# A change to a kernel

A Trainium2 kernel in raw Bass. Each change is traced through the code before it is run; then its result is given, and at the end why.

## The inputs

From the reference program:

~~~python
D_MODEL = 1024
BATCH = 1
SEQ = 512
DEPTH = 2
CHUNK = 64
N_MIXERS = 2
HEAD_DIM_GDN = 128
N_HEADS_GDN = D_MODEL // HEAD_DIM_GDN
GDN_DIM = N_HEADS_GDN * HEAD_DIM_GDN
CONV_K = 4
HEAD_DIM_FOX = 64
N_HEADS_FOX = D_MODEL // HEAD_DIM_FOX
FOX_DIM = N_HEADS_FOX * HEAD_DIM_FOX
Q_BLOCK = 128
N_GROUPS = 4
EXPERTS_PER_GROUP = 8
TOP_K = 2
D_EXPERT = D_MODEL // 4
EPS = 1e-6
kernel_name = 'hybrid_gdn_fox_hmoe_adaln'
_drawn_inputs = setup_inputs
def setup_inputs(seed: int = 0) -> dict:
    key = jax.random.key(seed)
    ks = jax.random.split(key, 24)
    nrm = lambda k, shape, s: jax.random.normal(k, shape, jnp.float32) * s
    n_a = (DEPTH + 1) // N_MIXERS
    n_b = DEPTH // N_MIXERS
    gdn_in = 4 * GDN_DIM + 2 * N_HEADS_GDN
    fox_in = 4 * FOX_DIM + N_HEADS_FOX
    dt = jnp.exp(jax.random.uniform(ks[7], (n_a, N_HEADS_GDN), jnp.float32,
                                    minval=math.log(1e-3), maxval=math.log(1e-1)))
    return {
        'x': nrm(ks[0], (BATCH, SEQ, D_MODEL), 1.0),
        'c': nrm(ks[1], (BATCH, D_MODEL), 1.0),
        'ada_w': nrm(ks[2], (DEPTH, D_MODEL, 6 * D_MODEL), 0.5 * D_MODEL ** -0.5),
        'ada_b': nrm(ks[3], (DEPTH, 6 * D_MODEL), 0.02),
        'gdn_w_in': nrm(ks[4], (n_a, D_MODEL, gdn_in), D_MODEL ** -0.5),
        'gdn_conv': nrm(ks[5], (n_a, CONV_K, 3 * GDN_DIM), CONV_K ** -0.5),
        'gdn_a_log': jnp.log(jax.random.uniform(ks[6], (n_a, N_HEADS_GDN), jnp.float32, minval=1.0, maxval=16.0)),
        'gdn_dt_bias': dt + jnp.log(-jnp.expm1(-dt)),
        'gdn_norm': 1.0 + nrm(ks[8], (n_a, HEAD_DIM_GDN), 0.02),
        'gdn_w_out': nrm(ks[9], (n_a, GDN_DIM, D_MODEL), GDN_DIM ** -0.5),
        'fox_w_in': nrm(ks[10], (n_b, D_MODEL, fox_in), D_MODEL ** -0.5),
        'fox_b_f': 3.0 + nrm(ks[11], (n_b, N_HEADS_FOX), 0.5),
        'fox_q_norm': 1.0 + nrm(ks[12], (n_b, HEAD_DIM_FOX), 0.02),
        'fox_k_norm': 1.0 + nrm(ks[13], (n_b, HEAD_DIM_FOX), 0.02),
        'fox_w_out': nrm(ks[14], (n_b, FOX_DIM, D_MODEL), FOX_DIM ** -0.5),
        'moe_w_group': nrm(ks[15], (DEPTH, D_MODEL, N_GROUPS), D_MODEL ** -0.5),
        'moe_b_group': nrm(ks[16], (DEPTH, N_GROUPS), 0.01),
        'moe_w_router': nrm(ks[17], (DEPTH, D_MODEL, N_GROUPS * EXPERTS_PER_GROUP), D_MODEL ** -0.5),
        'moe_b_router': nrm(ks[18], (DEPTH, N_GROUPS * EXPERTS_PER_GROUP), 0.01),
        'moe_w_gate_up': nrm(ks[19], (DEPTH, N_GROUPS, EXPERTS_PER_GROUP, D_MODEL, 2 * D_EXPERT), D_MODEL ** -0.5),
        'moe_w_down': nrm(ks[20], (DEPTH, N_GROUPS, EXPERTS_PER_GROUP, D_EXPERT, D_MODEL), D_EXPERT ** -0.5),
        'final_norm': 1.0 + nrm(ks[21], (D_MODEL,), 0.02),
    }
def setup_inputs(seed=0):
    import zlib
    import numpy as np
    out = dict(_drawn_inputs(seed))
    spreads = {}
    factors = {'gdn_norm': 6.449,
     'fox_b_f': 21.624,
     'fox_q_norm': 33.433,
     'fox_k_norm': 30.823,
     'moe_b_group': 30.096,
     'moe_b_router': 26.563,
     'final_norm': 7.515}
    for name, (base, spread) in spreads.items():
        noise = np.random.default_rng([zlib.crc32(name.encode()), seed]).standard_normal(out[name].shape)
        drawn = base * np.exp(spread * noise) if base else spread * noise
        out[name] = __import__('jax').numpy.asarray(drawn.astype(out[name].dtype))
    for name, factor in factors.items():
        out[name] = (out[name] * factor).astype(out[name].dtype)
    return out
~~~

## The kernel

This version passes the check below. Parts that the changes do not touch are left out, as marked.

~~~python
from contextlib import ExitStack
import numpy as np
import concourse.bass as bass
from concourse import mybir
F32 = mybir.dt.float32
F32R = mybir.dt.float32r
I32 = mybir.dt.int32
ALU = mybir.AluOpType
ACT = mybir.ActivationFunctionType
AX_X = mybir.AxisListType.X
P = 128
T, D = 512, 1024
NT, KD = T // P, D // P
# ... lines 14 to 23 left out
ADA_HEADS = 5
# ... lines 25 to 61 left out
def ds(i, n):
    return bass.ds(i, n)
class Link:
    def __init__(self, eng, sem, passed=None):
        self.eng, self.sem, self.base, self.k, self.passed = eng, sem, 0, 0, passed
# ... lines 67 to 83 left out
def build(nc, x, rows, ada_w, ada_b, gdn_w, gdn_ab, gdn_a_log, gdn_dt_bias, gdn_w_out,
          fox_w, fox_f, fox_b_f, fox_w_out, moe_rout_w, moe_rout_b, moe_w_gate_up, moe_w_down, final_norm, out):
    ctx = ExitStack()
    with ctx:
# ... lines 88 to 93 left out
        def sem(name):
            return ctx.enter_context(nc.semaphore(name))
# ... lines 96 to 123 left out
        before = sb("before", [P, P])
# ... lines 125 to 174 left out
        OT = cv(KD, T)
        after_ot = cv.at
        cv = Carve(after_ot)
        hrow = [cv(D) for _ in range(2)]
        sq_junk = cv(D)
        ymul = cv(512)
        def first_item(a):
            rows_of = lambda slot: Wr[:, slot].rearrange("p k n -> p (k n)")
            return (rows_of(1), rows_of(3), arena, Dr[:].rearrange("p s n -> p (s n)"))[a // 2][:, (a % 2) * 2048:(a % 2) * 2048 + 2048]
        cv = Carve(after_ot)
        cin = [cv(T + CONV - 1) for _ in range(2)]
        cv.at += 2
        qkv_at = cv.at
        qkv = [cv(T) for _ in range(3)]
        q_and_k = arena[:, qkv_at:qkv_at + 2 * T].rearrange("p (m t) -> p m t", m=2)
        sqq = cv(T)
        egB, dT = cv(T), cv(T)
        qg, qkT, aT, Xi = cv(T), cv(T), cv(T), cv(T)
        vb, kwn, kdec_k = cv(T), cv(T), cv(T)
        XiT, Pp = cv(T), cv(T)
        nt = [None] + [cv(T) for _ in range(LEVELS - 1)]
        vnew = cv(2, P)
        S = cv(P)
# ... lines 198 to 204 stand in the diff
        qkr = [cv(T) for _ in range(2)]
        sqr = [cv(T) for _ in range(2)]
        vT, eg, sgate, qh, kh = (cv(T) for _ in range(5))
        vS = cv(NT, P)
        cbS = cv(2, T)
        offs = [0, 128, 384, 768]
        cbT = [cv(1280) for _ in range(2)]
        sS = [cv(T) for _ in range(2)]
        pS = [cv(T) for _ in range(2)]
        pT = [cv(T) for _ in range(2)]
        cumn = cv(T)
        lf, tf1, tf2 = pS[0][:, 0:NT * 2 * H], sS[0][:, 0:NT * 2 * H], sS[1][:, 0:NT * 2 * H]
        mx, nmx, rsum = cv(8), cv(8), cv(8)
        rinv = cv(8)
        cv = Carve(7680)
        xg = [cv(D // 2) for _ in range(4)]
        xgT = [cv(4, P) for _ in range(2)]
        sg = [cv(P) for _ in range(2)]
        ac = [cv(P) for _ in range(2)]
        acT = [cv(P) for _ in range(2)]
        yo = [cv(512) for _ in range(2)]
        place = cv(2 * NT, P)
        tables_at = cv.at
# ... lines 228 to 242 left out
        both = cv((NT + 1) * NE)
# ... lines 244 to 278 left out
        PS = [ctx.enter_context(nc.psum_tensor(f"PS{i}", [P, 512], F32)) for i in range(8)]
# ... lines 280 to 290 left out
        ada_part, first_rows_ok = sem("ada_part"), sem("first_rows_ok")
        h_mod, ab_ps = sem("h_mod"), sem("ab_ps")
        ada_ps, ada_rowok = sem("ada_ps"), sem("ada_rowok")
        ada_out = sems("ada_out", 2)
        bc_in = sem("bc_in")
        gate_in = sem("gate_in")
        mix_w = sems("mix_w", 2)
        moe_w = sems("moe_w", 4) + [ada_in[0]]
        moe_w_from = (0, 0, 0, 0, 16 * 6 * ADA_HEADS)
        moe_d = sems("moe_d", 2) + [small_in, small2_in, ada_in[1]]
        moe_d_from = (0, 0, 16 * 4, 16 * 6, 16 * 4 * ADA_HEADS)
        n_rs, n_h, n_tr, n_ta, n_tb = sem("n_rs"), sem("n_h"), sem("n_tr"), sem("n_ta"), sem("n_tb")
        h_hi, h_lo = sem("h_hi"), sem("h_lo")
        w_hi, w_lo, w_lo_pool = sem("w_hi"), sem("w_lo"), sem("w_lo_pool")
        x_out = sem("x_out")
        proj_ps = sem("proj_ps")
        ev_pj = sem("ev_pj")
        conv_ok = sem("conv_ok")
        sq_ok = sem("sq_ok")
        decay_ps, decay_act, decay_dve = sem("decay_ps"), sem("decay_act"), sem("decay_dve")
        row_ok, gb_ps = sem("row_ok"), sem("gb_ps")
        rk_ok = sem("rk_ok")
        diff_ok, dT_ok, egb_ok = sem("diff_ok"), sem("dT_ok"), sem("egb_ok")
        qg_ok = sem("qg_ok")
# ... lines 315 to 321 stand in the diff
        fs_ps, fr_ok, qkh_ok = sem("fs_ps"), sem("fr_ok"), sem("qkh_ok")
        sqr_ok = sem("sqr_ok")
        vt_ps, vs_ok, sgt_ok = sem("vt_ps"), sem("vs_ok"), sem("sgt_ok")
        cum_out, cb_in, cbt_ok = sem("cum_out"), sem("cb_in"), sem("cbt_ok")
        sc_ps, sc_ok, pr_ok, pn_ok, pt_ps, pt_ok, pv_ps = (sem(n) for n in ("sc_ps", "sc_ok", "pr_ok", "pn_ok", "pt_ps", "pt_ok", "pv_ps"))
        on_ok = sem("on_ok")
        r_ps, r_e, r_both, r_rank, r_pos, idx_ok = (sem(n) for n in ("r_ps", "r_e", "r_both", "r_rank", "r_pos", "idx_ok"))
        hr_out = sems("hr_out", 2)
        y_in = ada_first
        slots_ps = sem("slots_ps")
        fin_ok = sem("fin_ok")
        M = {n: sem(f"moe_{n}") for n in ("xt_ps", "xt", "gu_ps", "sg", "ac", "at_ps", "at", "dn_ps", "yo", "cp_g", "cp_s")}
        M["xg"] = sems("moe_xg", 4)
        M["y"] = sems("moe_y", 2)
        M["done"] = sem("moe_done")
        more_free = sem("more_free")
        more_pe, more_dve, more_act = sem("more_pe"), sem("more_dve"), sem("more_act")
        more_cp = sems("more_cp", 2)
        more_xg = [sems(f"more_xg{i}_", 2) for i in range(2)]
        more_up, more_down, more_y = sems("more_up", 2), sems("more_down", 2), sems("more_y", 2)
        block = ctx.enter_context(nc.Block())
        t4 = lambda ap: ap.rearrange("p (n j) -> p n j", n=NT)
        over = lambda ap: ap.unsqueeze(2).to_broadcast([P, NT, P])
        @block.sync
        def _(sp):
# ... lines 347 to 353 left out
            def section_loads(w, h, slot, s):
                load(Wr[:, slot].rearrange("p k n -> p (k n)"), w[ds(h, 1)].rearrange("a p n -> p (a n)"), s)
# ... lines 356 to 373 left out
            def expert_load(i, e, slot):
                load(up_rows[slot], moe_w_gate_up[i, ds(e, 1)].rearrange("a p n -> p (a n)"), moe_w[slot])
            def down_load(i, e, slot):
                load(down_w[slot], moe_w_down[i, ds(e, 1)].rearrange("a p n -> p (a n)"), moe_d[slot])
            def ada_loads(d, parts):
                for r in parts:
# ... lines 380 to 385 left out
                    if r % 4 == 0:
                        if item < 4:
                            sp.wait_ge(first_rows_ok, 2)
                        else:
                            sp.wait_ge(ada_rowok, item - 3)
# ... lines 391 to 437 left out
            def experts(i):
# ... lines 439 to 485 left out
                def pair_of(j):
                    return [sp.value_load(item_i[0:1, ds(j * 2 + u, 1)], min_val=0, max_val=NE - 1) for u in range(2)]
                def up_more(e, u):
                    load(more_rows[u], moe_w_gate_up[i, ds(e, 1)].rearrange("a p n -> p (a n)"), more_up[u])
                def down_more(e, u):
                    load(Dr[:, u, :], moe_w_down[i, ds(e, 1)].rearrange("a p n -> p (a n)"), more_down[u])
# ... lines 492 to 530 left out
            def bias_rows(p):
                after(sp, cbt_ok, p * 2)
                load(cbS.rearrange("p a t -> p (a t)"),
                     cum_rows[ds(p * 2, 2), :].rearrange("a t -> (a t)").partition_broadcast(P), cb_in)
# ... lines 535 to 556 left out
        def _(pe):
            pairs = [0, 0]
            mm = nc.tensor.matmul
            tr = nc.tensor.transpose
            def tile(ap, n):
                return ap[:, n * P:n * P + P]
            def half_tile(ap, n):
                return ap[:, n * (P // 2):n * (P // 2) + P // 2]
            def busy(products):
                for _ in range(products):
                    mm(PS[7][:], ident[:], negmask[:, 0:4, :].rearrange("p l j -> p (l j)"), start=True, stop=True)
# ... lines 568 to 578 left out
            def narrow(phase, tiles, w, width):
                for n in tiles:
# ... lines 581 to 583 left out
                    for k in range(KD):
                        last = mm(PS[6][:, n * width:(n + 1) * width], tile(hT[:, k, :], n), w[:, k, :],
# ... lines 586 to 590 left out
            def quarters(bank, w, q):
                for kk in range(2):
                    for j in range(4):
                        last = mm(bank[32 * j:32 * j + 32, 0:ADA_W], cact[:, 2 * q + kk:2 * q + kk + 1].to_broadcast([P, 32]),
# ... lines 595 to 606 left out
            for i in range(2):
                for kk in range(2):
                    at = (2 * i + kk) * 4
                    last = mm(PS[1][:, at:at + 4], ada_acc[:, i, kk * P:kk * P + P], ident[:, 0:P:32], start=True, stop=True)
            last.then_inc(ada_ps, 1)
            for k in range(KD):
                pe.wait_ge(h_mod, k + 1)
                for n in range(NT):
                    last = mm(PS[6][:, n * 2 * H:(n + 1) * 2 * H], tile(hT[:, k, :], n), abW[:, k, :],
                              start=(k == 0 and n == 0), stop=(k == KD - 1 and n == NT - 1))
                last.then_inc(ab_ps, 1)
            def mm3(out_ap, a_hi, a_lo, b_hi, b_lo, k):
                mm(out_ap, a_hi, b_hi, start=(k == 0), stop=False)
                mm(out_ap, a_hi, b_lo, start=False, stop=False)
                return mm(out_ap, a_lo, b_hi, start=False, stop=(k == KD - 1))
# ... lines 622 to 640 left out
            mm(PS[5][:, 0:32], upto[:], la, start=True, stop=True)
            mm(PS[5][:, 32:64], ones[:], la, start=True, stop=True).then_inc(decay_ps, 1)
# ... lines 643 to 653 left out
            def front(d):
                pe.wait_ge(row_ok, d + 1)
                after(pe, ada_rowok, ada_stored(d))
                for n in range(NT):
                    last = mm(tile(PS[2], n), lah[:, n:n + 1].to_broadcast([P, P]), upto[:], start=True, stop=True)
                last.then_inc(gb_ps, 1)
                pe.wait_ge(sq_ok, d * 2 + 1)
                for n in range(NT):
                    last = tr(tile(PS[3], n), tile(qkv[1], n), ident[:])
                last.then_inc(k_ps, 1)
                for n in range(NT):
                    last = mm(PS[4 + n // 2][:, (n % 2) * 256:(n % 2) * 256 + 256].rearrange("p (m t) -> p m t", m=2),
                              tile(qkv[1], n), q_and_k[:, :, n * P:n * P + P], start=True, stop=True)
                    if n % 2 == 1:
                        last.then_inc(kq_ps, 1)
            def delta(d, fill, par, more=True):
                with_ada = not isinstance(d, int) or d < ADA_HEADS
                fill(0, 7)
                pe.wait_ge(xt_ok, d + 1)
                after(pe, ro_ok, d)
                for n in range(NT):
                    last = tr(tile(PS[6], n), tile(XiT, n), ident[:])
                last.then_inc(x1_ps, 1)
                fill(7, 9)
                for l in range(1, LEVELS):
# ... lines 679 to 685 left out
                    for n in range(NT):
                        cols_p = P if l < LEVELS - 1 else P // 2
                        last = mm(PS[4][:, n * P:n * P + cols_p], tile(nt[l], n), Xi[:, n * P:n * P + cols_p], start=True, stop=True)
                    last.then_inc(p_ps, 1)
                    fill(7 + 2 * l, 8 + 2 * l)
                    if with_ada:
                        ada_parts(d, (None, (0, 1), (2,), (3,), (4,), (5,), (6, 7))[l])
                    if l == 2:
                        pe.wait_ge(kd_ok, d + 1)
                        pe.wait_ge(sq_ok, d * 2 + 2)
                        for n in range(NT):
                            last = tr(tile(PS[3], n), tile(qkv[2], n), ident[:])
                        last.then_inc(v_ps, 1)
                    if l > 1:
                        pe.wait_ge(lv_ok, lv - 2)
                    pe.wait_ge(p_ok, d * 6 + l)
                    if l < LEVELS - 1:
                        for n in range(NT):
                            last = mm(packed(half_tile(PS[5], n), l), tile(XiT, n), half_of(tile(Pp, n), l, 0), start=True, stop=True)
                        last.then_inc(lv_ps, 1)
                    for n in range(NT):
                        if l < LEVELS - 1:
                            last = mm(packed(half_tile(PS[6], n), l), tile(Pp, n), half_of(tile(XiT, n), l, 1), start=True, stop=True)
                        else:
                            last = mm(half_tile(PS[6], n)[0:P // 2], Pp[:, n * P:n * P + P // 2], XiT[:, n * P + P // 2:n * P + P],
# ... lines 711 to 737 stand in the diff
                        last = mm(PS[6][:, 0:P], tile(kdec_k, n), vnew[:, n % 2, :], start=True, stop=True)
# ... lines 739 to 745 stand in the diff
                mm(PS[6][:], ones[:], osq, start=True, stop=True).then_inc(sso_ps, 1)
            def out_part(layer, w_sem, ready, fills):
                def fill(a, b):
                    for f in range(2 * (KD - 1) * a // fills, 2 * (KD - 1) * b // fills):
                        u, k = f // (KD - 1), f % (KD - 1)
                        if f == 0:
                            pe.wait_ge(ready, H - 2)
                            pe.wait_ge(w_sem[0], (layer + 1) * MIX_W)
                            out_banks_free(layer, 1)
                        if f == KD - 1:
                            out_banks_free(layer, 0)
                        if f == KD - 2:
                            pe.wait_ge(ready, H - 1)
                        mm(PS[u][:], tile(OT[:, k, :], u), Wr[:, 0, k, :], start=(k == 0), stop=False)
                return fill
            def out_banks_free(layer, less):
                pe.wait_ge(ev_pj if layer == 0 else fev, 4 * H - less)
            project(0, 0, KD, 4 * KD)
            front(0)
            def step(s, slot):
                delta(s - 1, lambda a, b: project(s, slot, a, b), 1 - slot)
            step(1, 1)
            for j in range(2):
# ... lines 769 to 773 left out
            def out_projection(layer, w_sem, ready, ready_n):
                pe.wait_ge(modq_in, 32 * (layer + 1))
                for k in range(KD):
                    last = mm(PS[3][:, 0:NG + NE], modq[:, layer, 0, k:k + 1].to_broadcast([P, P]), routW[:, layer, k, :],
# ... lines 778 to 781 left out
                for nh in range(2):
                    pe.wait_ge(w_sem[nh], (layer + 1) * MIX_W)
                    for n in range(NT):
# ... lines 785 to 787 left out
                        for k in range(KD - 1 if u < 2 else 0, KD):
                            last = mm(PS[u % 2][:], tile(OT[:, k, :], n), Wr[:, nh, k, :], start=(k == 0), stop=(k == KD - 1))
# ... lines 790 to 805 left out
            def experts(i):
# ... lines 807 to 810 left out
                mm(PS[4][:, 0:(NT + 1) * NE], before[:], both, start=True, stop=False)
                for a in range(NT):
                    last = mm(PS[4][:, (a + 1) * NE:(NT + 1) * NE], ones[:],
                              both[:, a * NE:(a + 1) * NE].unsqueeze(1).to_broadcast([P, NT - a, NE]), start=False, stop=(a == NT - 1))
                last.then_inc(r_rank, 1)
                def slot_products(part, c0, c1, cols_of):
                    pe.wait_ge(r_pos, 5 * i + (2 if part == 1 else 2 + part))
                    for u in range(2 * NT):
                        if part == 1 and u == NT:
                            pe.wait_ge(r_pos, 5 * i + 3)
                        last = mm(PS[5][:, 256 + c0:256 + c1], place[:, u, :], cols_of[:, u, 0:c1 - c0], start=(u == 0), stop=(u == 2 * NT - 1))
# ... lines 822 to 829 left out
                def gate_up_parts(out_bank, rows_t, w):
                    for k in range(KD):
                        at = rows_t[:, k % 4, C * (k // 4):C * (k // 4) + C]
                        for g in range(2):
                            last = mm(out_bank[C * g:C * g + C, 0:DE], at, w[:, k, g * DE:g * DE + DE], start=(k == 0), stop=(k == KD - 1))
                    return last
                def down_parts(out_bank, act_t, w):
                    for k in range(2):
                        for g in range(2):
                            last = mm(out_bank[C * g:C * g + C, :], act_t[:, C * k:C * k + C],
                                      w[:, k * D + g * 512:k * D + g * 512 + 512], start=(k == 0), stop=(k == 1))
                    return last
                def gate_up_two(out_bank, rows_t, ws):
                    for k in range(KD):
                        for g in range(2):
                            for b in range(2):
                                at = C * (k // 4) + 32 * b
                                last = mm(out_bank[C * g + 32 * b:C * g + 32 * b + 32, 0:DE], rows_t[:, k % 4, at:at + 32],
                                          ws[b][:, k, g * DE:g * DE + DE], start=(k == 0), stop=(k == KD - 1))
                    return last
                def down_two(out_bank, act_t, ws):
                    for k in range(2):
                        for g in range(2):
                            for b in range(2):
                                at = C * k + 32 * b
                                last = mm(out_bank[C * g + 32 * b:C * g + 32 * b + 32, :], act_t[:, at:at + 32],
# ... lines 856 to 942 left out
            def gate_sums():
                pe.wait_ge(decay_dve, 6)
                w16 = 2 * H
                for n in range(NT):
                    for a in range(n + 1):
                        last = mm(tile(PS[5], n)[0:w16, :], lf[:, a * w16:(a + 1) * w16], (upto if a == n else ones)[:],
# ... lines 949 to 963 left out
            def attend(p, fill):
                for m in range(2):
                    bank = PS[7 - 2 * m]
                    pe.wait_ge(sqr_ok, p * 2 + (m + 1))
                    mm(bank[:], halves_r[:], sqr_hi[:, m, :], start=True, stop=False)
                    mm(bank[:], halves_r[:], sqr_lo[:, m, :], start=False, stop=True).then_inc(fs_ps, 1)
                fill(0, 2)
# ... lines 971 to 974 left out
                fill(2, 7)
                def scores(qt):
# ... lines 977 to 981 left out
                    for a in range(2):
                        mm(PS[2 + a][:, 0:w], tile(qh, qt)[64 * a:64 * a + 64, :], kh[64 * a:64 * a + 64, 0:w],
                           start=True, stop=True).then_inc(sc_ps, 1)
                scores(0)
                for qt in range(NT):
                    fill(*((7, 10), (12, 16), (18, 21), (24, 28))[qt])
# ... lines 988 to 1001 left out
                    fill(*((10, 12), (16, 18), (21, 24), (28, 32))[qt])
# ... lines 1003 to 1005 left out
                    for n in range(qt + 1):
                        for a in range(2):
                            last = mm(tile(PS[6], qt)[64 * a:64 * a + 64, :], vS[:, n, 64 * a:64 * a + 64], tile(pT[a], n),
# ... lines 1009 to 1011 left out
            for k in range(KD + 2):
                if k < KD:
                    mm(PS[6][:, (NT - 1) * 2 * H:NT * 2 * H], tile(hT[:, k, :], NT - 1), fW[:, k, :],
# ... lines 1015 to 1031 left out
        def _(act):
# ... lines 1033 to 1036 left out
            def cp(dst, src):
                return nc.scalar.copy(dst, src)
# ... lines 1039 to 1044 left out
            def weights_hi(slot, pieces):
                for k in pieces:
                    cp(Whi[:, slot * KD + k, :], Wr[:, slot, k, :]).then_inc(w_hi, 1)
            def h_parts(phase):
# ... lines 1049 to 1053 left out
                for k in range(KD):
                    cp(hHi[:, k, :], hT[:, k, :]).then_inc(h_hi, 1)
# ... lines 1056 to 1071 left out
            def take_tile(phase, n):
# ... lines 1073 to 1079 left out
                cp(hT[:, 0:4, n * P:n * P + P], PS[2 + 2 * (n % 2)][:].rearrange("p (k j) -> p k j", k=4)).then_inc(n_ta, 1)
# ... lines 1081 to 1095 left out
            for k in range(KD):
                act.wait_ge(h_mod, k + 1)
                cp(hHi[:, k, :], hT[:, k, :]).then_inc(h_hi, 1)
# ... lines 1099 to 1103 left out
            link(A(t_ab2, t_ab2, ACT.Ln, bias=one_ap))
            A(beta, beta, ACT.Exp, scale=-1.0).then_inc(decay_act, 1)
            act.wait_ge(decay_dve, 3)
            link(A(nbeg, gc, ACT.Exp))
            link(A(kdecay, kdecay, ACT.Exp))
            A(egl, egl, ACT.Exp).then_inc(decay_act, 1)
            def take_product(s, m):
                act.wait_ge(proj_ps, s * 4 + (m + 1))
                if m == 2:
                    act.wait_ge(conv_ok, s * 3 + 1)
                else:
                    after(act, conv_ok, s * 3 + (-1 if m == 1 else 0))
                cp(cin[m % 2][:, CONV - 1:], PS[m % 2][:]).then_inc(ev_pj, 1)
            def delta(d, s, take, par, w_n=None):
                act.wait_ge(k_ps, d + 1)
                for n in range(NT):
                    ins = A(aT[:, n * P:n * P + P], PS[3][:, n * P:n * P + P], ACT.Square, accum_out=ssk[:, n:n + 1])
                link(ins)
                link(A(lnk, ssk, ACT.Ln, bias=eps_ap))
                A(rk, lnk, ACT.Exp, scale=-0.5)
                A(irk, lnk, ACT.Exp, scale=0.5).then_inc(rk_ok, 1)
                act.wait_ge(diff_ok, d + 1)
                A(dT, dT, ACT.Exp).then_inc(dT_ok, 1)
                A(egB, PS[2][:], ACT.Exp).then_inc(egb_ok, 1)
# ... lines 1128 to 1133 stand in the diff
                cp(Xi, PS[6][:]).then_inc(x1_ok, 1)
                for l in range(1, LEVELS):
                    act.wait_ge(p_ps, d * 6 + l)
                    if l < LEVELS - 1:
                        cp(Pp, PS[4][:]).then_inc(p_ok, 1)
                    else:
                        cp(half_of(Pp, l, 0), half_of(PS[4][:], l, 0)).then_inc(p_ok, 1)
                    if l == 4:
                        take(1)
                    if w_n is not None:
                        if l == 1:
                            act.wait_ge(mix_w[par], w_n * 16)
# ... lines 1146 to 1158 stand in the diff
                log_exp_tables()
            def head_norm(d):
                act.wait_ge(sso_ps, d + 1)
                link(A(rB, PS[6][:], ACT.Ln, bias=eps_c[:, 2:3], scale=1.0 / P))
                A(rB, rB, ACT.Exp, scale=-0.5).then_inc(ro_ok, 1)
            def take_gate(d, par):
                act.wait_ge(proj_ps, d * 4 + 4)
                cp(gate_s[par], PS[1][:]).then_inc(ev_pj, 1)
            def silus(s, gate, n):
                if n == 0 and s is not None:
                    act.wait_ge(conv_ok, s * 3 + 2)
                    A(qkv[1], qkv[1], ACT.Silu)
                if n == 1 and s is not None:
                    A(qkv[0], qkv[0], ACT.Silu).then_inc(sq_ok, 1)
                if n == 2 and gate is not None:
                    A(gate, gate, ACT.Silu)
                if n == 3 and s is not None:
                    act.wait_ge(conv_ok, s * 3 + 3)
                    A(qkv[2], qkv[2], ACT.Silu).then_inc(sq_ok, 1)
            def ada_item(d, i):
                if not isinstance(d, int) or d < ADA_HEADS:
                    act.wait_ge(ada_rowok, d * 2 + (i + 1))
                    act.dma_start(ada_rows[ds(d * 2 + (2 + i), 1)].rearrange("a j c -> (a j) c"), ada_acc[0:97:32, i, :]).then_inc(ada_out[i], 16)
            def step(s, slot, w_n=None):
# ... lines 1183 to 1199 left out
            def experts(i):
# ... lines 1201 to 1211 left out
                def act_turned(e, u):
# ... lines 1213 to 1215 left out
                    cp(acT[u], PS[4][:, 0:P]).then_inc(m["at"], 1)
# ... lines 1217 to 1238 left out
                with act.If(n_p > 0):
                    with act.Fori(0, n_p) as j:
# ... lines 1241 to 1244 left out
                        for u in range(2):
                            act.wait_ge(more_pe, jj * 8 + (13 + 2 * u))
                            cp(acT[u], PS[4][:, 0:P]).then_inc(more_act, 1)
# ... lines 1248 to 1257 left out
            def take_pair(p, m):
                act.wait_ge(fpj_ps, p * 4 + (m + 1))
                if m < 2:
# ... lines 1261 to 1264 left out
                    ins = cp(qkr[m], PS[m][:])
                elif m == 2:
                    after(act, vt_ps, p)
                    ins = cp(vT, PS[0][:])
# ... lines 1269 to 1272 left out
            def attend(p, take, par, w_n=None):
# ... lines 1274 to 1279 left out
                cp(vS.rearrange("p n c -> p (n c)"), PS[4][:]).then_inc(vs_ok, 1)
                if w_n is not None:
                    act.wait_ge(mix_w[par], MIX_W + w_n * 16)
                for qt in range(NT):
# ... lines 1284 to 1290 left out
                    if qt == 0:
                        take(0)
                    if w_n is not None:
                        weights_hi(par, (2 * qt,))
                    for a in range(2):
# ... lines 1296 to 1299 left out
                        cp(pT[a][:, 0:w], PS[4 + a][:, 0:w]).then_inc(pt_ok, 1)
                    if qt > 0:
                        take(qt)
# ... lines 1303 to 1323 left out
        def _(dve):
            pairs = [0, 0]
            TT, TS, STT = nc.vector.tensor_tensor, nc.vector.tensor_scalar, nc.vector.scalar_tensor_tensor
# ... lines 1327 to 1345 left out
            def h_tile(phase, n):
# ... lines 1347 to 1352 left out
                link(STT(out=hrow[n % 2], in0=X[:, n, :], scalar=rstd[:, n:n + 1], in1=scaleB, op0=ALU.mult, op1=ALU.mult))
# ... lines 1354 to 1397 left out
            link(STT(out=la, in0=t_ab, scalar=0.0, in1=t_ab2, op0=ALU.max, op1=ALU.add))
# ... lines 1399 to 1407 left out
            TS(nbeg, nbeg, -1.0, None, ALU.mult).then_inc(decay_dve, 1)
            dve.wait_ge(decay_dve, 4)
            def hcol(ap, d):
                return over(ap[:, ds(d * NT, NT)])
            def conv(s, m, taps_now=range(CONV)):
                src = cin[m % 2]
                for j in taps_now:
                    tap = taps[:, j * 3 + m:j * 3 + m + 1]
                    if j == 0:
                        dve.wait_ge(row_ok, s + 1)
                        dve.wait_ge(ev_pj, s * 4 + (m + 1))
                        link(TS(qkv[m], src[:, 0:T], tap, None, ALU.mult))
                    else:
                        ins = STT(out=qkv[m], in0=src[:, j:j + T], scalar=tap, in1=qkv[m], op0=ALU.mult, op1=ALU.add)
# ... lines 1422 to 1425 left out
            def exponents(d):
                dve.wait_ge(gb_ps, d + 1)
                for n in range(NT):
                    cs = slice(n * P, n * P + P)
                    ins = STT(out=dT[:, cs], in0=PS[2][:, cs], scalar=gc[:, ds(d * NT + n, 1)], in1=negtri[:],
                              op0=ALU.subtract, op1=ALU.add)
                ins.then_inc(diff_ok, 1)
            def ada_item(d, i):
                dve.wait_ge(ada_part, d * ADA_PER_HEAD + 4 * (i + 1))
                after(dve, ada_out[i], d * 16)
                TT(ada_acc[:, i, :], (PS[2], PS[7])[i][:, 0:ADA_W], ada_bias[:, i, :], ALU.add).then_inc(ada_rowok, 1)
            def head_out(d, par):
                dve.wait_ge(ro_ok, d + 1)
                link(STT(out=rB, in0=PS[7][:], scalar=cols[:, 104:105], in1=rB, op0=ALU.mult, op1=ALU.mult))
                TT(OT[:, ds(d, 1), :].rearrange("p a t -> p (a t)"), rB, gate_s[par], ALU.mult).then_inc(ot_ok, 1)
            def delta(d, s, par, split=True):
                product = lambda n, m: PS[4 + n // 2][:, (n % 2) * 256 + m * P:(n % 2) * 256 + m * P + P]
                dve.wait_ge(rk_ok, d + 1)
                TT(kdk, rk, kdecay[:, ds(d * NT, NT)], ALU.mult)
                link(TT(rb, rk, beta[:, ds(d * NT, NT)], ALU.mult))
                link(TT(bj, rb, rk, ALU.mult))
                dve.wait_ge(dT_ok, d + 1)
                dve.wait_ge(kq_ps, d * 2 + 2)
                for n in range(NT):
                    cs = slice(n * P, n * P + P)
                    ins = STT(out=aT[:, cs], in0=product(n, 1), scalar=bj[:, n:n + 1], in1=dT[:, cs], op0=ALU.mult, op1=ALU.mult)
                ins.then_inc(at_ok, 1)
                dve.wait_ge(at_ok, d + 1)
                link(TT(t4(XiT), t4(aT), negmask[:, 0:1, :].to_broadcast([P, NT, P]), ALU.mult))
                TT(t4(XiT), t4(XiT), ident[:].unsqueeze(1).to_broadcast([P, NT, P]), ALU.add).then_inc(xt_ok, 1)
                for n in range(NT):
                    cs = slice(n * P, n * P + P)
                    ins = STT(out=qkT[:, cs], in0=product(n, 0), scalar=rk[:, n:n + 1], in1=dT[:, cs], op0=ALU.mult, op1=ALU.mult)
# ... lines 1459 to 1465 stand in the diff
                for l in range(1, LEVELS):
                    lv = d * (2 * LEVELS - 3) + 2 * l
                    if l < LEVELS - 1:
                        dve.wait_ge(lv_ps, lv - 1)
                        TT(half_of(Xi, l, 0), half_of(Xi, l, 0), packed(PS[5][:, 0:T // 2], l), ALU.add).then_inc(lv_ok, 1)
                    dve.wait_ge(lv_ps, lv if l < LEVELS - 1 else lv - 1)
                    rows_p = slice(0, P if l < LEVELS - 1 else P // 2)
                    TT(half_of(XiT, l, 1)[rows_p], half_of(XiT, l, 1)[rows_p], packed(PS[6][:, 0:T // 2], l)[rows_p],
                       ALU.add).then_inc(lv_ok, 1)
                    if l in (3, 6) and (not isinstance(d, int) or d < ADA_HEADS):
                        ada_item(d, l // 3 - 1)
                    if l == 2:
                        dve.wait_ge(v_ps, d + 1)
                        TT(t4(vb), t4(PS[3][:]), over(irk), ALU.mult).then_inc(vb_ok, 1)
                    for k in PIECES[l] if split else ():
                        dve.wait_ge(w_hi, d * KD + (2 * KD + k + 1))
                        at = ds((d % 2) * KD + k, 1)
                        TT(Wlo[:, at, :], Wr[:, 0:2].rearrange("p s k n -> p (s k) n")[:, at, :], Whi[:, at, :],
                           ALU.subtract).then_inc(w_lo, 1)
                    if s is not None and l in (2, 3):
                        conv(s, 0, (2 * l - 4, 2 * l - 3))
                    if s is not None and l in (5, 6):
                        conv(s, 1, (2 * l - 10, 2 * l - 9))
                for n in range(NT - 1):
                    dve.wait_ge(s_ps, d * 3 + (n + 1))
                    if n == 0:
                        cpv(S, PS[6][:, 0:P]).then_inc(s_ok, 1)
                    else:
# ... lines 1494 to 1499 stand in the diff
                TT(osq, osq, sqq, ALU.add).then_inc(osum_ok, 1)
                if s is not None:
                    exponents(s)
            for m in range(3):
                conv(0, m)
            exponents(0)
            delta(0, 1, 0)
            for j in range(2):
                delta(j * 2 + 1, j * 2 + 2, 1)
                delta(j * 2 + 2, j * 2 + 3, 0)
            delta(H - 3, H - 2, 1)
            delta(H - 2, H - 1, 0, split=False)
            delta(H - 1, None, 1, split=False)
            head_out(H - 1, 1)
            def out_projection(layer):
                phase = 2 * layer + 1
                dve.wait_ge(modq_in, 32 * (layer + 1))
                link(TS(modq[:, layer, 1, :], modq[:, layer, 1, :], 1.0, None, ALU.add))
                dve.wait_ge(slots_ps, 4 * layer + 1)
                TT(routB[:, layer, :], routB[:, layer, :], PS[3][:, 0:NG + NE], ALU.add)
                for k in range(KD):
                    ins = TS(routW[:, layer, k, :], routW[:, layer, k, :], modq[:, layer, 1, k:k + 1], None, ALU.mult)
                ins.then_inc(r_pos, 1)
                dve.wait_ge(x_in, 16 * (layer + 2))
                dve.wait_ge(gate_in, 48 * layer + 16)
                for u in range(2 * NT):
                    nh, n = u // NT, u % NT
                    cs = slice(nh * 512, nh * 512 + 512)
# ... lines 1528 to 1530 left out
                    link(TT(ymul, PS[u % 2][:], gateB[:, cs], ALU.mult))
                    TT(X[:, n, cs], X[:, n, cs], ymul, ALU.add).then_inc(wo_ok, 1)
# ... lines 1533 to 1542 left out
            def route(i):
# ... lines 1544 to 1548 left out
                for n in range(NT):
                    ins = STT(out=lg[:, n, :], in0=PS[6][:, n * (NG + NE):(n + 1) * (NG + NE)], scalar=rstd[:, n:n + 1], in1=routB[:, i, :],
# ... lines 1551 to 1553 left out
                def first_max(src, w, mval, onehot, scratch):
                    link(red(mval, src, AX_X, ALU.max))
                    link(TT(scratch, src, b4(mval, w), ALU.is_equal))
                    link(STT(out=scratch, in0=scratch, scalar=-1000.0, in1=iot(w), op0=ALU.mult, op1=ALU.add))
# ... lines 1558 to 1566 left out
                link(STT(out=el8, in0=o1, scalar=4 * NEG, in1=el8, op0=ALU.mult, op1=ALU.add))
# ... lines 1568 to 1584 left out
                link(STT(out=key, in0=cnt, scalar=float(NE), in1=iota_e[:], op0=ALU.mult, op1=ALU.subtract))
# ... lines 1586 to 1607 left out
            def by_rows(i):
# ... lines 1609 to 1613 left out
                link(STT(out=order_s, in0=rank_e, scalar=own[:], in1=iota_e[:], op0=ALU.is_equal, op1=ALU.mult))
# ... lines 1615 to 1628 left out
            def blocks_of(slots, n):
# ... lines 1630 to 1632 left out
                link(STT(out=pos_m, in0=pos_b, scalar=-float(C), in1=slots, op0=ALU.mult, op1=ALU.add))
# ... lines 1634 to 1640 left out
            def item_rows():
# ... lines 1642 to 1646 left out
                link(STT(out=slot_p, in0=over_p, scalar=float(C * NI), in1=slot_p, op0=ALU.mult, op1=ALU.add))
                blocks_of(slot_p, NI + 1)
            def rows_over():
# ... lines 1650 to 1655 left out
                for b in range(1, NB):
                    link(STT(out=over_n, in0=over_r, scalar=b * C + 0.5, in1=over_n, op0=ALU.is_gt, op1=ALU.add))
            def more_places():
# ... lines 1659 to 1662 left out
                link(STT(out=more_at, in0=before_n, scalar=float(C), in1=cap, op0=ALU.mult, op1=ALU.subtract))
# ... lines 1664 to 1666 left out
                link(STT(out=slot_p, in0=over_p, scalar=float(NO_ROW), in1=slot_p, op0=ALU.mult, op1=ALU.add))
                link(TS(slot_p, slot_p, -float(NO_ROW), None, ALU.add))
            def more_items():
# ... lines 1670 to 1672 left out
                link(STT(out=item_s, in0=item_d, scalar=-0.5, in1=item_s, op0=ALU.is_gt, op1=ALU.mult))
# ... lines 1674 to 1683 left out
            def slot_table(part, c0, c1):
                cs = slice(c0, c1)
                made = PS[5][:, 256 + c0:256 + c1]
                dve.wait_ge(slots_ps, part)
                link(TS(slot_t[:, cs], made, 0.5, float(NO_ROW), ALU.is_lt, ALU.mult))
                link(STT(out=slot_f[:, cs], in0=made, scalar=half_m1[:], in1=slot_t[:, cs], op0=ALU.add, op1=ALU.add))
                cpv(slot_i[:, cs], slot_f[:, cs])
                link(TS(slot_t[:, cs], slot_f[:, cs], 2 * T - 0.5, float(-2 * T), ALU.is_ge, ALU.mult))
                TT(slot_g[:, cs], slot_f[:, cs], slot_t[:, cs], ALU.add).then_inc(idx_ok, 1)
# ... lines 1693 to 1772 left out
            def combine(i):
# ... lines 1774 to 1779 left out
                for n in range(NT):
                    dve.wait_ge(y_in[n], 32 * (i + 2))
                    link(STT(out=X[:, n, :], in0=Y[0][:, n, :], scalar=w1[:, n:n + 1], in1=X[:, n, :], op0=ALU.mult, op1=ALU.add))
                    STT(out=X[:, n, :], in0=Y[1][:, n, :], scalar=w2[:, n:n + 1], in1=X[:, n, :], op0=ALU.mult, op1=ALU.add).then_inc(wo_ok, 1)
# ... lines 1784 to 1786 left out
            def finish_tile(phase, n):
                if phase < 4:
                    take_tile(phase, n)
                else:
                    dve.wait_ge(n_rs, 4 * phase + n + 1)
                    STT(out=X[:, n, :], in0=X[:, n, :], scalar=rstd[:, n:n + 1], in1=shiftB, op0=ALU.mult, op1=ALU.mult).then_inc(fin_ok, 1)
# ... lines 1793 to 1802 left out
            STT(out=lf, in0=tf1, scalar=0.0, in1=tf2, op0=ALU.min, op1=ALU.subtract).then_inc(decay_dve, 1)
# ... lines 1804 to 1808 left out
            def attend(p, more=True):
                dve.wait_ge(fr_ok, p * 2 + 1)
                STT(out=qh, in0=qkr[0], scalar=cols[:, 105:106], in1=sqr[0], op0=ALU.mult, op1=ALU.mult).then_inc(qkh_ok, 1)
                dve.wait_ge(fr_ok, p * 2 + 2)
                STT(out=kh, in0=qkr[1], scalar=cols[:, 106:107], in1=sqr[1], op0=ALU.mult, op1=ALU.mult).then_inc(qkh_ok, 1)
# ... lines 1814 to 1838 left out
                TT(OT[:, ds(p, 1), :].rearrange("p a t -> p (a t)"), PS[6][:], sgate, ALU.mult).then_inc(on_ok, 1)
# ... lines 1840 to 1852 left out
        def _(pool):
# ... lines 1854 to 1862 left out
            sel(out=ident[:], in_=ident[:], pattern=[[-1, P]], compare_op=ALU.not_equal, fill=1.0, base=0, channel_multiplier=1)
            sel(out=upto[:], in_=ones[:], pattern=[[1, P]], compare_op=ALU.is_ge, fill=0.0, base=0, channel_multiplier=-1).then_inc(consts, 1)
            sel(out=before[:], in_=ones[:], pattern=[[1, P]], compare_op=ALU.is_ge, fill=0.0, base=-1, channel_multiplier=-1)
# ... lines 1866 to 1887 left out
            def weights_lo(slot, n, pieces=range(KD)):
                for k in pieces:
                    pool.wait_ge(w_hi, n + (k + 1))
                    at = ds(slot * KD + k, 1)
# ... lines 1892 to 1899 left out
            def head_rows(s):
# ... lines 1901 to 1904 left out
                g.tensor_copy(taps[:].unsqueeze(2), cols[:, 0:3 * CONV * KD].rearrange("p (c h) -> p c h", h=KD)[:, :, ds(s, 1)])
                g.tensor_copy(lah, la[:, ds(s * NT, NT)]).then_inc(row_ok, 1)
            def delta(d, s, par):
# ... lines 1908 to 1911 left out
                for l in range(1, LEVELS):
                    g.tensor_tensor(t4(nt[l]), t4(aT), negmask[:, l:l + 1, :].to_broadcast([P, NT, P]), ALU.mult).then_inc(nt_ok, 1)
# ... lines 1914 to 1921 left out
            def experts(i):
# ... lines 1923 to 1940 left out
                def take(e, u):
                    if isinstance(e, int):
                        gather(u, slot_g[:, e:e + 1], m["xg"][u])
                        return
                    g.tensor_copy(gidx_i[:, u, :], slot_g[:, ds(e, 1)]).then_inc(m["cp_g"], 1)
                    pool.wait_ge(m["cp_g"], e + (i * (NI - 8) - 7))
                    passed()
                    gather(u, gidx_i[:, u, :], m["xg"][u])
                def take_again(e, q):
                    pool.wait_ge(m["xt_ps"], e + (B + 1))
                    passed()
                    take(e + 4, q)
                def put(e, q, y_n):
# ... lines 1954 to 1957 left out
                    g.tensor_copy(sidx[:, u, :], slot_i[:, ds(e, 1)]).then_inc(m["cp_s"], 1)
# ... lines 1959 to 1962 left out
                for e in range(4):
                    take(e, e)
# ... lines 1965 to 1977 left out
                def gather_more(j, u):
                    g.tensor_copy(gidx_i[:, u, :], slot_g[:, ds(j * 2 + (u + NI), 1)]).then_inc(more_cp[i], 1)
                def scatter_more(j, u):
                    g.tensor_copy(sidx[:, 2 + u, :], slot_i[:, ds(j * 2 + (u + NI), 1)]).then_inc(more_cp[i], 1)
# ... lines 1982 to 2031 left out
            def attend(p, split=True):
# ... lines 2033 to 2035 left out
                for a in range(2):
                    for qt in range(NT):
                        w = (qt + 1) * P
                        last = g.affine_select(out=cbT[a][:, offs[qt]:offs[qt] + w], in_=cbS[:, a, 0:w], pattern=[[-1, w]],
                                               compare_op=ALU.is_ge, fill=NEG, base=qt * P, channel_multiplier=1)
# ... lines 2041 to 2098 left out
~~~

## The check

Each version is built for the chip and then run in the instruction-level simulator with its race detector on. The run must end, and the outputs must be finite and agree with the reference within bounds. A version can fail by a data race, a semaphore race, a deadlock, NaN or inf, wrong values, a read of memory that it has not written, or a refusal by the build. The simulator fills memory that was never written with NaN and refuses most reads of bytes that still belong to an earlier tile. The race detector takes semaphore waits and drains, with what follows from them, as order. Queue order serves between TensorE's matmuls and transposes, except in the row-tile case below; on another engine it does not order a compute instruction's write after an earlier compute instruction's read, whatever the distance. It also counts as data races, when nothing orders them, two engines on one PSUM bank and 32-partition quadrant, reads included; two matmuls from different row tiles of one tiling mode into one bank and quadrant; and two Pool instructions in which different Q7 cores both read or both write the same 16 partitions, the cores being counted from each operand's start partition. A wait on an engine's compute instruction covers its earlier compute instructions. Most reads of SBUF or PSUM bytes last written under another tensor's name are refused, padding included.

## Change 1, to the kernel above

~~~diff
--- before.py
+++ after.py
@@ -198,7 +198,7 @@
         la, gc, beta, nbeg, kdecay, egl, t_ab, t_ab2 = (cv(H * NT) for _ in range(8))
         lah = cv(NT)
         ssk, lnk, rk, irk, rb, bj, kdk = (cv(NT) for _ in range(7))
-        nWT = aT
+        kept_k = kwn
         gate_s = [shiftB[:, 0:T], shiftB[:, T:2 * T]]
         osq, rB = scaleB[:, 0:T], scaleB[:, T:2 * T]
         cv = Carve(after_ot)
@@ -315,7 +315,7 @@
         v_ps, k_ps, kq_ps = sem("v_ps"), sem("k_ps"), sem("kq_ps")
         vb_ok, kd_ok, at_ok, qkt_ok, xt_ok = sem("vb_ok"), sem("kd_ok"), sem("at_ok"), sem("qkt_ok"), sem("xt_ok")
         nt_ok, x1_ps, x1_ok, p_ps, p_ok, lv_ps, lv_ok = (sem(n) for n in ("nt_ok", "x1_ps", "x1_ok", "p_ps", "p_ok", "lv_ps", "lv_ok"))
-        wt_ps, wt_ok, vn_ps, vn_ok, s_ps, s_ok = (sem(n) for n in ("wt_ps", "wt_ok", "vn_ps", "vn_ok", "s_ps", "s_ok"))
+        ks_ps, u_ok, vn_ps, vn_ok, s_ps, s_ok = (sem(n) for n in ("ks_ps", "u_ok", "vn_ps", "vn_ok", "s_ps", "s_ok"))
         o_ps, osq_ok, osum_ok, sso_ps, ro_ok, ot_ok = (sem(n) for n in ("o_ps", "osq_ok", "osum_ok", "sso_ps", "ro_ok", "ot_ok"))
         wo_ps, wo_ok, modc_in = sem("wo_ps"), sem("wo_ok"), sem("modc_in")
         fpj_ps, fev = sem("fpj_ps"), sem("fev")
@@ -711,27 +711,27 @@
                                       start=True, stop=True)
                     last.then_inc(lv_ps, 1)
                     fill(8 + 2 * l, 9 + 2 * l)
-                fill(21, 24)
+                fill(21, 22)
                 pe.wait_ge(lv_ok, (d + 1) * (2 * LEVELS - 3))
-                for n in range(NT):
-                    last = mm(tile(PS[4], n), tile(kwn, n), tile(XiT, n), start=True, stop=True)
-                last.then_inc(wt_ps, 1)
+                f = 22
                 for n in range(NT):
                     if n == 0:
                         pe.wait_ge(vb_ok, d + 1)
-                    last = mm(PS[5][:, 0:P], tile(XiT, n), tile(vb, n), start=True, stop=(n == 0))
-                    if n > 0:
-                        if n == 1:
-                            pe.wait_ge(wt_ok, d + 1)
+                    else:
                         pe.wait_ge(s_ok, d * 3 + n)
-                        last = mm(PS[5][:, 0:P], tile(nWT, n), S, start=False, stop=True)
-                    last.then_inc(vn_ps, 1)
-                    fill(24 + 2 * n, 25 + 2 * n)
+                        mm(tile(PS[4], n), tile(kept_k, n), S, start=True, stop=True).then_inc(ks_ps, 1)
+                        mm(tile(PS[7], n), S, tile(qg, n), start=True, stop=False)
+                        fill(f, f + 1)
+                        f += 1
+                        pe.wait_ge(u_ok, d * 3 + n)
+                    mm(PS[5][:, 0:P], tile(XiT, n), tile(vb, n), start=True, stop=True).then_inc(vn_ps, 1)
+                    fill(f, f + 1)
+                    f += 1
                     if n == 0:
                         after(pe, ot_ok, d)
                         pe.wait_ge(qg_ok, d + 1)
-                    else:
-                        mm(tile(PS[7], n), S, tile(qg, n), start=True, stop=False)
+                        if with_ada:
+                            pe.wait_ge(ada_rowok, d * 2 + 2)
                     pe.wait_ge(vn_ok, d * 4 + (n + 1))
                     last = mm(tile(PS[7], n), vnew[:, n % 2, :], tile(qkT, n), start=(n == 0), stop=True)
                     if n < NT - 1:
@@ -739,7 +739,9 @@
                         last.then_inc(s_ps, 1)
                     else:
                         last.then_inc(o_ps, 1)
-                    fill(25 + 2 * n, 26 + 2 * n)
+                    if n < NT - 1:
+                        fill(f, f + 1)
+                        f += 1
                 if more:
                     front(d + 1)
                 pe.wait_ge(osum_ok, d + 1)
@@ -1128,6 +1130,7 @@
                 if not isinstance(d, int) or d > 0:
                     head_norm(d - 1)
                 A(sqq, qkv[0], ACT.Square, scale=0.128)
+                cp(kept_k, qkv[1])
                 take_gate(d, par)
                 take(0)
                 act.wait_ge(x1_ps, d + 1)
@@ -1146,13 +1149,12 @@
                         weights_hi(par, PIECES[l])
                     if l == 4:
                         ada_item(d, 0)
-                act.wait_ge(wt_ps, d + 1)
-                cp(nWT, PS[4][:]).then_inc(wt_ok, 1)
-                take(2)
-                ada_item(d, 1)
                 for n in range(NT):
                     act.wait_ge(vn_ps, d * 4 + (n + 1))
                     nc.scalar.mul(vnew[:, n % 2, :], PS[5][:, 0:P], rb[:, n:n + 1]).then_inc(vn_ok, 1)
+                    if n == 0:
+                        take(2)
+                        ada_item(d, 1)
                     silus(s, gate_s[par], n)
                 act.wait_ge(o_ps, d + 1)
                 A(osq, PS[7][:], ACT.Square).then_inc(osq_ok, 1)
@@ -1459,7 +1461,6 @@
                 ins.then_inc(qkt_ok, 1)
                 dve.wait_ge(egb_ok, d + 1)
                 TT(qg, qkv[0], egB, ALU.mult).then_inc(qg_ok, 1)
-                TT(t4(kwn), t4(PS[3][:]), hcol(nbeg, d), ALU.mult)
                 TT(t4(kdec_k), t4(PS[3][:]), over(kdk), ALU.mult).then_inc(kd_ok, 1)
                 if not isinstance(d, int) or d > 0:
                     head_out(d - 1, 1 - par)
@@ -1494,6 +1495,10 @@
                         dve.wait_ge(s_ok, d * 3 + n)
                         STT(out=S, in0=S, scalar=egl[:, ds(d * NT + n, 1)], in1=PS[6][:, 0:P],
                             op0=ALU.mult, op1=ALU.add).then_inc(s_ok, 1)
+                    cs = slice((n + 1) * P, (n + 2) * P)
+                    dve.wait_ge(ks_ps, d * 3 + (n + 1))
+                    STT(out=vb[:, cs], in0=PS[4][:, cs], scalar=nbeg[:, ds(d * NT + (n + 1), 1)], in1=vb[:, cs],
+                        op0=ALU.mult, op1=ALU.add).then_inc(u_ok, 1)
                     if s is not None:
                         conv(s, 2, ((0, 1), (2,), (3,))[n])
                 dve.wait_ge(osq_ok, d + 1)
~~~

### Trace

1. The hunks, in diff order.
- Names: `nWT = aT` goes and `kept_k = kwn` comes, over the same bytes as `kwn`.
- Semaphores: `wt_ps, wt_ok` become `ks_ps, u_ok`.
- PE chain: the four W products into PS[4] go. For n = 1..3, K·S goes into PS[4] tile n, S·qg into PS[7] tile n moves earlier, and a `u_ok` wait follows. PS[5] takes one product per n. An `ada_rowok` wait is added and the fills are renumbered.
- ACT: `cp(kept_k, qkv[1])` is added. The `wt_ps` wait and nWT copy go. `take(2)` and `ada_item(d, 1)` move behind the first vnew scaling.
- DVE: the `kwn` product goes. An STT updates `vb` tile n+1 from PS[4] tile n+1 and `nbeg`, and increments `u_ok`.

2. Is the algebra the same? The old result was XiT^T·vb + (kwn^T·XiT)^T·S, where kwn is the token-major k scaled by `nbeg` per token, so it equals XiT^T·(vb + nbeg·(K·S)). The new `mm(tile(PS[4], n), tile(kept_k, n), S)` has a [feature, token] stationary operand, giving [token, value] = K·S. The STT multiplies by column `d * NT + (n + 1)`, the layout that `hcol(nbeg, d)` used, and adds `vb`. For n = 0 both versions take XiT^T·vb alone. Raw k is used in both, and the `rb` scaling is unchanged. The values agree.

3. Who writes `kept_k` before PE reads it? ACT does, in each delta, before `cp(Pp, ...).then_inc(p_ok, 1)`. PE waits `p_ok, d * 6 + l` at every level before the chain, and a wait on an ACT compute instruction covers its earlier compute instructions. The source `qkv[1]` was activated on ACT. ACT starts delta with `k_ps, d + 1`, raised after PE waited `sq_ok, d * 2 + 1`, which sits on the Silu of `qkv[0]`, behind that of `qkv[1]`. The same-engine read after write is therefore covered by a semaphore.

4. Can `qkv[1]` change before the copy reads it, or `kept_k` before PE is done? DVE's `conv(s, 1, ...)` at l = 5 waits `ev_pj, s * 4 + 2`, raised by `take(1)` at l = 4, after the copy. The in-place Silu waits `conv_ok, s * 3 + 2`. The next head's copy comes after ACT waited `o_ps, d + 1`, which PE raises after its n = 3 read of `kept_k`. Both close.

5. Does PS[4] collide? ACT's last PS[4] read is the l = 6 half copy, and PE waits `p_ok, d * 6 + 6`. At n = 1 PE writes tile 1 and raises `ks_ps` to 3d+1. DVE reads tile 1 and raises `u_ok` to 3d+1. PE touches PS[0]/PS[1] through `fill` and PS[7], then waits `u_ok, d * 3 + 1`. At n = 2 it writes PS[4] only after that, and n = 3 likewise ends with 3d+3. `front(d + 1)` writes PS[4] later still. No overlap remains.

6. PS[5]: the n = 0 write follows `lv_ok` at its full count, so DVE's level reads are over. Each later write follows `vn_ok, d * 4 + n`, so ACT's read of the previous tile is over. `front` writes PS[5] after `vn_ok, d * 4 + 4`.

7. PS[7]: the Trainium skill's PSUM page says a `first_mm` matmul clears the bits of its whole bank on the quadrants it writes. S·qg for tile n now opens before a fill and the PS[5] product. Does anything start a group in PS[7] before the vnew·qkT product? The K·S product uses PS[4], and the printed `out_part` fill uses PS[0]/PS[1]. The body of `project` is left out, but its results are taken by `take_product` and `take_gate` from PS[0]/PS[1]. `busy` does write PS[7], but no printed fill calls it. Tile n-1 is complete by PE order, so losing its bits costs nothing.

8. PS[7] also carries the second ada item, read by DVE as `(PS[2], PS[7])[i]`. ACT formerly ran `ada_item(d, 1)` before raising `vn_ok`, which ordered that read before PE's first PS[7] write. With the call moved, does a race open? The new `pe.wait_ge(ada_rowok, d * 2 + 2)` stands before the n = 0 PS[7] product. DVE raises the count to 2d+1 at l = 3 and 2d+2 at l = 6. PE issued the parts (6, 7) at l = 6 before this wait, so DVE can reach it. Heads 0..4 have ada on all three engines: d = 0 is an integer under 5 and the loop gives 1..4. Heads 5..7 skip it. It closes.

9. Updating `vb`: tile n+1 was written by DVE at l = 2. The STT waits `ks_ps`, raised by PE after its n = 0 wait on `vb_ok, d + 1`, so the DVE read after write is ordered. PE reads tile n+1 only after `u_ok`. STT has one PSUM tensor input and one SBUF tensor input, with a [P, 1] SBUF scalar, which is legal. `nbeg` was ordered by `decay_dve, 4`.

10. S: at n = 1 PE reads S twice after `s_ok, 3d+1`. DVE rewrites S after `s_ps, 3d+2`, raised by a later PE product. At the next head `cpv(S, ...)` waits `s_ps` 3(d+1)+1, after the n = 3 reads. `qg_ok` is awaited at n = 0, before the moved product first runs at n = 1.

11. Fills: levels end at 21, then (21,22). n = 0 takes 22 and 23; n = 1 takes 24 to 26; n = 2 takes 27 to 29; n = 3 takes 30 and 31. The total is 32. Product m = 2 ends with fill (23,24).

12. Can the chain deadlock? PE at n = 0 waits `vn_ok, 4d+1`. ACT gives this before `take(2)`. PE then raises `s_ps` to 3d+1 and runs fill (23,24), so `take(2)` gets `proj_ps, 4s+3`; its `conv_ok, 3s+1` comes from l = 3. DVE does S, waits `ks_ps` 3d+1 (PE needs only `s_ok` 3d+1), raises `u_ok`, then `conv(s, 2)` waits `ev_pj, 4s+3` from `take(2)`. PE fill (24,25) opens m = 3 in PS[1], freed by `take(1)`. At n = 2 PE waits `s_ok` 3d+2, for which DVE waits `s_ps` 3d+2, raised at n = 1. At n = 3 the pattern repeats, ending with `o_ps`. No cycle.

13. Last heads: in delta(6) m = 3 ends at fill (31,32), so `take_gate(7)` can proceed. In delta(7) `out_part` waits `ready` up to 7, raised by `head_out(6)` early in DVE's delta(7), and `ev_pj` 32 from `take_gate(7)`. PE's `osum_ok` wait comes after everything they need.

14. Losing the nWT write: ACT's Square into `aT` in the next head needs Pool's reads of `aT` to be over. Those feed `nt[l]`, which PE uses at each level; PE's wait on `nt_ok` lies in omitted lines, but the old ACT copy into `aT` rested on the same edge. ACT now follows `o_ps`, later than `wt_ps`. `vnew` slots keep their order through `vn_ps`. The removed `kwn` product carried no increment, and `kd_ok` still covers DVE's PS[3] reads.

15. No fault was met. The riskiest access is PE's first PS[7] write after `ada_item` moved on ACT, closed by `pe.wait_ge(ada_rowok, d * 2 + 2)`. Next comes the PS[4] exchange, closed by `pe.wait_ge(u_ok, d * 3 + n)`. The remaining doubt is in omitted lines such as the body of `project`. The forecast is that the version passes.

Verdict before the run: it passes the check (chance of passing: 88 in 100).

### Result

The version passed the check. It also gave the right result on a Trainium2 chip.

## Why change 1 passed

A near version failed with a data race:

~~~text
PsumBankConflict: PSUM bank conflict (core 0): PE WRITE(PS7) and the earlier DVE READ(PS7) both use PSUM bank 7, partitions 0-31, and nothing orders them: the earlier instruction is DVE instruction #122 and engine PE is only synchronized with DVE instructions through #121.
Prior Instruction I-11224 : DVE TensorTensor wait:S[ada_part]>=8 out=[dt.float32@ada_acc_set+256:[[512, 128], [1, 256]]] in=[dt.float32@PS7_set:[[512, 128], [1, 256]], dt.float32@ada_bias_set+256:[[512, 128], [1, 256]]] op=AluOpType.add  update:S[ada_rowok]++1
[cut]
~~~

From that version to this one:

~~~diff
--- before.py
+++ after.py
@@ -731,4 +731,6 @@
                         after(pe, ot_ok, d)
                         pe.wait_ge(qg_ok, d + 1)
+                        if with_ada:
+                            pe.wait_ge(ada_rowok, d * 2 + 2)
                     pe.wait_ge(vn_ok, d * 4 + (n + 1))
                     last = mm(tile(PS[7], n), vnew[:, n % 2, :], tile(qkT, n), start=(n == 0), stop=True)
~~~

The weak point is PSUM bank 7. DVE's `ada_item(d, 1)` reads it through `(PS[2], PS[7])[i][:, 0:ADA_W]`, and PE then writes `tile(PS[7], n)` for the head output.

Before the change, ACT ran its own `ada_item(d, 1)`, which waits `ada_rowok, d * 2 + 2`, before the first `vn_ok` increment. PE's `vn_ok` wait therefore also ordered the DVE read. The change moves that ACT call behind the n = 0 `vn_ok` increment, so the indirect order is lost.

PE's `lv_ok` wait does not replace it. At l = 6 the last `lv_ok` instruction stands just before `ada_item(d, 1)`. The added `pe.wait_ge(ada_rowok, d * 2 + 2)` orders the read directly, and DVE can always reach that count because PE issues parts `(6, 7)` earlier.

The near version lacks only this wait and its `if with_ada:`. Its message shows the DVE add with `wait:S[ada_part]>=8` on PS7, item 1 of head 0, as instruction #122, with PE synchronized through #121. #121 is likely the last `lv_ok` add. The PE write is likely the n = 0 `vnew`·`qkT` product, which the message does not name.

The rule, two engines on one bank and 32-partition quadrant unordered, comes from the check and the message. The Trainium skill's PSUM page states the same hazard for the chip.

The trace in hindsight. The forecast was right. Step 8 decided it: it found that moving `ada_item(d, 1)` on ACT removes the old order and closed the gap with `ada_rowok, d * 2 + 2`. The near version's message confirms exactly that risk.

Recounted: the fills run 21 to 32, `lv_ok` gains 11 per head, and `ada_rowok` gains 2 per head for heads 0 to 4.

Steps 4, 7, 12 and 13 rested partly on left-out bodies of `project` and of the `take` argument, and step 14 on an unseen `nt_ok` wait. The pass settles those doubts for this check, with no race, deadlock or wrong value found. The separate chip run gave the right result.

To carry over. When a wait or a call containing one moves past a semaphore increment on an intermediate engine, check which other engines relied on that increment for indirect order. Look especially at a PSUM bank shared between the main chain and side work, and confirm that waits or drains still order the consumer after the side work, directly or through another engine.
